# A change to a kernel

A Trainium2 kernel in Tile. Each change is traced through the code before it is run; then its result is given, and at the end why.

## The inputs

From the reference program:

~~~python
D_MODEL = 1024
BATCH = 1
SEQ = 512
DEPTH = 2
N_A = DEPTH // 2
N_B = DEPTH - N_A
EXPAND = 2
D_INNER = EXPAND * D_MODEL
SSM_HEAD_DIM = 64
SSM_HEADS = D_INNER // SSM_HEAD_DIM
N_GROUPS = 4
HEADS_PER_GROUP = SSM_HEADS // N_GROUPS
D_STATE = 128
CONV_K = 4
CONV_DIM = D_INNER + 2 * N_GROUPS * D_STATE
IN_PROJ_DIM = 2 * D_INNER + 2 * N_GROUPS * D_STATE + SSM_HEADS
CHUNK = 128
DT_MIN = 0.001
DT_MAX = 0.1
SB_HEAD_DIM = 64
SB_HEADS = D_MODEL // SB_HEAD_DIM
SB_WIDTH = SB_HEADS * SB_HEAD_DIM
SB_BLOCK = 128
PLE_DIM = 256
NORM_EPS = 1e-6
DEPTH_2 = 1
N_MEM = 256
GRID_W = 64
HY_W = 512
NA_HEADS = 8
NA_HEAD_DIM = 64
NA_W = NA_HEADS * NA_HEAD_DIM
NA_WIN_ROWS = 8
NA_WIN_COLS = 16
SC_W = 512
XA_HEADS = 4
XA_HEAD_DIM = D_MODEL // XA_HEADS
D_FF = 2816
HY_ORDER = 2
HY_EMB = 33
HY_HIDDEN = 64
HY_FAST_DECAY = 0.3
HY_SLOW_DECAY = 1.5
HY_TARGET = 1e-2
N_BRANCH = 3
EPS = 1e-6
PROJ_W = 3 * HY_W + 3 * NA_W + 3 * SC_W + N_BRANCH * D_MODEL
_drawn_inputs = setup_inputs
def setup_inputs(seed=0):
    out = dict(first_inputs(seed))
    for name, value in second_inputs(seed + 1).items():
        if name != "x":
            out[name + "_2"] = value
    return out
def setup_inputs(seed=0):
    import zlib
    import numpy as np
    out = dict(_drawn_inputs(seed))
    spreads = {}
    factors = {'m_conv_b': 4.257,
     'kv_norm': 3.125,
     'k_norm': 7.627,
     's_norm': 3.112,
     'q_norm': 6.162,
     'ple_norm': 4.375,
     'gate_bias_2': 49.919,
     'hy_b1_2': 8.0,
     'hy_b2_2': 24.091,
     'hy_freq_2': 22.553,
     'hy_bias_2': 7.847,
     'na_rpb_2': 180.493,
     'mem_norm_2': 16.272,
     'hy_w2_2': 2.707,
     'hy_w3_2': 2.679}
    for name, (base, spread) in spreads.items():
        noise = np.random.default_rng([zlib.crc32(name.encode()), seed]).standard_normal(out[name].shape)
        drawn = base * np.exp(spread * noise) if base else spread * noise
        out[name] = __import__('jax').numpy.asarray(drawn.astype(out[name].dtype))
    for name, factor in factors.items():
        out[name] = (out[name] * factor).astype(out[name].dtype)
    return out
~~~

## The kernel

This version passes the check below. Parts that the changes do not touch are left out, as marked.

~~~python
import math
from contextlib import ExitStack, contextmanager
import numpy as np
import concourse.bass as bass
import concourse.tile as tile
from concourse import mybir
F32 = mybir.dt.float32
F32R = mybir.dt.float32r
I32 = mybir.dt.int32
AF = mybir.ActivationFunctionType
ALU = mybir.AluOpType
AX = mybir.AxisListType
P = 128
T = 512
D = 1024
KC = D // P
EPS = 1e-6
UNIT = 1024
NEG = -1e30
MAGIC = 1.5 * 2.0 ** 23
TWO_PI = (6.28125, 0.0019350051879882812, 3.019916050561733e-07)
PI_BELOW = 3.1415925
LN_EXP_SET = 6
NA_START = (0, 64, 192, 256)
NA_CHUNKS = (((0, 0, 64), (1, 64, 128)), ((1, 0, 128), (2, 128, 128)),
             ((2, 0, 128), (3, 128, 128)), ((3, 64, 128), (4, 192, 64)))
NA_VTOK = ((0, 64), (64, 128), (192, 128), (320, 128), (448, 64))
FFG = (8, 8, 6)
def _cols(w, kc):
    k, n = w.shape
    return w.reshape(kc, P, n // P, P).transpose(2, 1, 0, 3).reshape(n // P, P, kc * P)
def _krows(w, c0, n):
    return w[c0 * P:(c0 + n) * P]
def _grouped(a, n):
    m, p, k = a.shape
    return a.reshape(m // n, n, p, k).transpose(0, 2, 1, 3).reshape(m // n, p, n * k)
def _vcols(w, g):
    return w[:, g * 512:(g + 1) * 512].reshape(4, 2, P, 512).transpose(0, 2, 1, 3).reshape(4, P, 1024)
def _unit_table(a):
    u = {}
    def put(kind, arrays):
        for i, m in enumerate(arrays):
            u[kind, i] = m
# ... lines 44 to 70 left out
N_UNITS = 297
PHASES = ("proj", "mamba", "ple0", "stick", "ple1", "filter", "mix", "wout", "mem", "cross", "ffn")
def _vec(v):
    v = np.asarray(v).reshape(-1, P)
    return np.ascontiguousarray(v.T)
def _params(a):
    parts = []
    def put(name, m):
        assert (name, m.shape[1]) == PARAMS[len(parts)]
        parts.append(m)
# ... lines 81 to 104 left out
    put("hyb", z)
    return np.concatenate(parts, 1)
def _consts():
    i = np.arange(P)
    ident = np.eye(P)
    ones = np.ones((P, P))
    tri = (i[:, None] <= i[None, :]).astype(float)
    strict = (i[:, None] < i[None, :]).astype(float)
    negtri = -(i[:, None] >= i[None, :]).astype(float)
    hs = np.zeros((P, 2))
    hs[:64, 0] = 1
    hs[64:, 1] = 1
    sgn = np.stack([(-1.0) ** i, -((-1.0) ** i)], 1)
    parts = [("ident", ident), ("ones", ones), ("tri", tri), ("strict", strict), ("dmask", (1 - strict) * NEG), ("negtri", negtri),
             ("negones", -ones), ("hs", hs), ("sgn", sgn)]
    at, n = {}, 0
    for k, m in parts:
        at[k] = (n, m.shape[1])
        n += m.shape[1]
    return np.concatenate([m for _, m in parts], 1).astype(np.float32), at
def _na_bias(rpb):
    heads = rpb.shape[0]
    c = np.arange(64)
    cs = np.clip(c - 8, 0, 48)
# ... lines 129 to 139 left out
def _hyena_consts():
    f32 = np.float32
    L = T
# ... lines 143 to 160 left out
def pack(a, order):
# ... lines 162 to 167 left out
    cst, _ = _consts()
# ... lines 169 to 174 left out
    w["par"] = par
    w["cst"] = cst
    w["nab"] = _na_bias(a["na_rpb_2"][0])
    w["hyz"] = zz
    w["hydec"] = dec
    w["hydft"] = dft
    hw = np.zeros((64, 128 + 2048), np.float32)
    hw[:33, :64] = a["hy_w1_2"][0]
    hw[:, 64:128] = a["hy_w2_2"][0]
    hw[:, 128:] = a["hy_w3_2"][0]
    w["hyw"] = hw
    w["hybias"] = np.ascontiguousarray(a["hy_bias_2"][0].reshape(1, 1024))
    return w
PARAMS = (("m_norm", 8), ("cw", 96), ("cb", 24), ("yg", 16), ("dsk", 16), ("kvn", 8), ("sn", 8), ("ple", 16),
          ("kn", 1), ("qn", 1), ("ng", 48), ("mn", 8), ("gb", 24), ("hyw", 36), ("scw", 12), ("fw", 132),
          ("dtb", 32), ("alog", 32), ("hyb", 4))
SHAPES = dict(wts=(N_UNITS, P, UNIT), xT=(P, KC, T), pT=(P, 2, 2, T), memT=(P, KC, 256), par=(P, sum(n for _, n in PARAMS)),
              cst=(P, 900), nab=(8, P, 1024), hyz=(33, 1024), hydec=(P, 4096), hydft=(P, 512), hyw=(64, 2176), hybias=(1, 1024))
def weave(main, side, rate=1.0):
    due = 0.0
    for _ in main:
        due += rate
        while due >= 1.0:
            due -= 1.0
            next(side, None)
    for _ in side:
        pass
def run(gen):
    for _ in gen:
        pass
def _inst(i):
    return getattr(i, "ins", i)
class Net:
    def __init__(self, ctx, tc, io, out):
# ... lines 209 to 211 left out
        pool = lambda n, b, **k: ctx.enter_context(tc.tile_pool(name=n, bufs=b, **k))
# ... lines 213 to 217 left out
        self.res = self.cpool.tile([P, KC, T], F32, tag="res", name="res")
        cst, par = io["cst"], io["par"]
        self.c = self.cpool.tile([P, cst.shape[1]], F32, tag="cst", name="cst")
        self.p = self.cpool.tile([P, par.shape[1]], F32, tag="par", name="par")
# ... lines 222 to 234 left out
    def phase(self, name, **banks):
        with self.tc.tile_pool(name=name, bufs=2) as self.php, \
                self.tc.tile_pool(name=name + "_ps", bufs=1, space=bass.MemoryType.PSUM) as self.ps:
            self.banks = banks
            yield
    def start(self, units):
        nc = self.nc
        self.pt0 = self.slot(8, F32)
        nc.sync.dma_start(self.pt0[:, :2], self.io["pT"][:, 0])
        for _ in range(units):
            self._load()
        for c in range(0, KC, 2):
            nc.sync.dma_start(self.res[:, c:c + 2], self.io["xT"][:, c:c + 2])
        nc.sync.dma_start(self.c, self.io["cst"])
        nc.sync.dma_start(self.p, self.io["par"])
        self.ident = self.cst("ident")
        self.ones = self.cst("ones")
    def halves(self):
        nc = self.nc
        self.half = self.cpool.tile([P, 24 + 24 * 5 + 16], F32, tag="half", name="half")
        nc.vector.tensor_scalar(self.half[:, 0:24], self.pv("gb", 0, 24), 0.5, None, ALU.mult)
        nc.vector.tensor_scalar(self.half[:, 24:120], self.pv("cw", 0, 96), 0.5, None, ALU.mult)
        nc.vector.tensor_scalar(self.half[:, 120:144], self.pv("cb", 0, 24), 0.5, None, ALU.mult)
        nc.vector.tensor_scalar(self.half[:, 144:160], self.pv("yg", 0, 16), 0.5, None, ALU.mult)
    def cst(self, k):
        o, n = self.c_at[k]
        return self.c[:, o:o + n]
    def pv(self, k, i=0, n=1):
        o = self.p_at[k] + i
        return self.p[:, o:o + n]
    def name(self, s):
        self.n += 1
        return f"{s}{self.n}"
    def tmp(self, tag, shape, bufs, dt=F32):
        return self.tp.tile(shape, dt, tag=tag, name=self.name(tag), bufs=bufs)
    def ptmp(self, tag, shape, bufs, dt=F32):
        return self.php.tile(shape, dt, tag=tag, name=self.name(tag), bufs=bufs)
    def t512(self):
        return self.tmp("t", [P, T], 5)
    def psum(self, tag):
        return self.ps.tile([P, T], F32, tag=tag, name=self.name(tag), bufs=self.banks[tag])
    def acc(self):
        return self.psum("acc")
    def pp(self):
        return self.psum("pp")
    def slot(self, i, dt=F32R, shape=(P, 4, T)):
        return self.act.tile(list(shape), dt, tag=f"s{i}", name=self.name(f"s{i}_"), bufs=1)
    def pair(self, i):
        return self.slot(2 * i), self.slot(2 * i + 1)
    def _load(self):
        i = self.next_load
        t = self.spool.tile([P, UNIT], F32, tag="raw", name=self.name("raw"), bufs=3)
        self.nc.sync.dma_start(t, self.io["wts"][i])
        self.raw[i] = t
        self.next_load += 1
    def _split(self):
        i = self.next_split
        while self.next_load <= i:
            self._load()
        t = self.raw.pop(i)
        h = self.spool.tile([P, UNIT], F32R, tag="wh", name=self.name("wh"), bufs=3)
        l = self.spool.tile([P, UNIT], F32R, tag="wl", name=self.name("wl"), bufs=3)
        for s in (slice(0, 512), slice(512, 1024)):
            self.nc.scalar.copy(h[:, s], t[:, s])
            self.nc.vector.tensor_sub(l[:, s], t[:, s], h[:, s].bitcast(F32))
        self.ready[i] = (h, l)
        self.next_split += 1
    def take(self, kind, i):
        n = len(self.order)
        self.order.append((kind, i))
        while self.next_load < min(n + 4, self.total):
            self._load()
        while self.next_split < min(n + 3, self.total):
            self._split()
        return self.ready.pop(n)
    def mm3(self, acc, wh, wl, xh, xl, start, stop):
        mm = self.nc.tensor.matmul
        mm(acc, wh, xh, start=start, stop=False)
        mm(acc, wh, xl, start=False, stop=False)
        mm(acc, wl, xh, start=False, stop=stop)
    def dense(self, acc, w, x, base=0, kc=KC, start=True, stop=True, c0=0):
        wh, wl = w
        for c in range(kc):
            s = slice(base + c * P, base + (c + 1) * P)
            xh, xl = x[c0 + c]
            self.mm3(acc, wh[:, s], wl[:, s], xh, xl, start and c == 0, stop and c == kc - 1)
    def split(self, hi, lo, src, scale=None):
        nc = self.nc
        if scale is None:
            nc.scalar.copy(hi, src)
            nc.vector.tensor_sub(lo, src, hi.bitcast(F32))
        else:
            nc.scalar.activation(hi, src, AF.Copy, scale=scale)
            nc.vector.scalar_tensor_tensor(lo, src, scale, hi.bitcast(F32), ALU.mult, ALU.subtract)
    def chunks(self, *pairs):
        return [(h[:, c], l[:, c]) for h, l in pairs for c in range(4)]
    def load_tables(self, index):
        def load():
            return self.nc.scalar.add_instruction(mybir.InstLoadActFuncSet(
                name=self.nc.get_next_instruction_name(), act_func_set_id=index, ins=[], outs=[],
                engine=mybir.EngineType.Activation))
        if self.last_table is None:
            self.table_load = load()
        else:
            with self.tc.issue_after(_inst(self.last_table)):
                self.table_load = load()
    def table_act(self, *a, **k):
        with self.tc.issue_after(_inst(self.table_load)):
            return self.nc.scalar.activation(*a, **k)
    def rsqrt(self, v, y):
        nc = self.nc
        t = self.tmp("rs_t", list(v.shape), 2)
        nc.vector.tensor_scalar(y.bitcast(I32), v.bitcast(I32), 1, None, ALU.logical_shift_right)
        nc.vector.tensor_scalar(y.bitcast(I32), y.bitcast(I32), -1, 0x5F3759DF, ALU.mult, ALU.add)
        nc.vector.tensor_scalar(v, v, -0.5, None, ALU.mult)
        for _ in range(3):
            nc.vector.tensor_mul(t, y, y)
            nc.vector.tensor_mul(t, t, v)
            nc.vector.scalar_tensor_tensor(y, t, 1.5, y, ALU.add, ALU.mult)
    def square_into(self, ssum, src, first, scale=1.0):
        nc = self.nc
        n = src.shape[-1]
        if first:
            nc.scalar.activation(ssum, src, AF.Square, scale=scale)
        else:
            t = self.t512()[:, :n]
            nc.scalar.activation(t, src, AF.Square, scale=scale)
            nc.vector.tensor_add(ssum, ssum, t)
    def norm_of(self, ssum, width, n=T, want_b=True):
        nc = self.nc
        k = n // P
        st = self.pp()
        for j in range(k):
            nc.tensor.matmul(st[:, 2 * j:2 * j + 2], ssum[:, j * P:(j + 1) * P], self.ones[:, :2], start=True, stop=True)
        v = self.tmp("nv", [P, 4], 2)
        nc.vector.tensor_scalar(v[:, :k], st[:, 0:2 * k].rearrange("p (j t) -> p j t", t=2)[:, :, 0], 1.0 / width, EPS, ALU.mult, ALU.add)
        rt = self.tmp("rt", [P, 4], 2)
        self.rsqrt(v[:, :k], rt[:, :k])
        rb = self.bcast(rt, n) if want_b else None
        return rt, rb
    def bcast(self, rt, n):
        nc = self.nc
        k = n // P
        bp = self.pp()
        for j in range(k):
            e = self.tmp("ex", [P, P], 2)
            nc.vector.tensor_scalar(e, self.ones, rt[:, j:j + 1], None, ALU.mult)
            nc.tensor.transpose(bp[:, j * P:(j + 1) * P], e, self.ident)
        rb = self.tmp("rb", [P, T], 2)
        nc.scalar.copy(rb[:, :n], bp[:, :n])
        return rb
    def proj(self, i):
        nc = self.nc
        if i == 0:
            raw, hi, lo = self.pt0, self.slot(9), self.slot(10)
        else:
            raw = None
            hi, lo = self.ptmp("pjh", [P, 2, T], 1, F32R), self.ptmp("pjl", [P, 2, T], 1, F32R)
        for c in range(2):
            if raw is None:
                r = self.t512()
                nc.sync.dma_start(r, self.io["pT"][:, i, c])
            else:
                r = raw[:, c]
            self.split(hi[:, c], lo[:, c], r)
        xs = [(hi[:, c], lo[:, c]) for c in range(2)]
        d = self.pj[i] = self.dram.tile([P, KC, T], F32, tag=f"pj{i}", name=f"pj{i}")
        for m in range(KC):
            if m % 4 == 0:
                w = self.take(f"pj{i}", m // 4)
            acc = self.acc()
            self.dense(acc, w, xs, base=(m % 4) * 256, kc=2)
            e = self.t512()
            nc.scalar.copy(e, acc)
            nc.sync.dma_start(d[:, m], e)
            yield
    def mamba(self):
        nc = self.nc
        V, S, TE = nc.vector, nc.scalar, nc.tensor
        ssum = self.tmp("ssum", [P, T], 1)
        for c in range(KC):
            self.square_into(ssum, self.res[:, c], c == 0)
        _, rb = self.norm_of(ssum, D)
        x0, x1 = self.pair(0), self.pair(1)
        xn = self.chunks(x0, x1)
        for c in range(KC):
            t = self.t512()
            V.scalar_tensor_tensor(t, self.res[:, c], self.pv("m_norm", c), rb, ALU.mult, ALU.mult)
            self.split(*xn[c], t)
        acc = self.acc()
# ... lines 425 to 431 left out
        for j in range(4):
            TE.transpose(tok[:, j * 32:(j + 1) * 32], dtT[:, j * P:(j + 1) * P], self.ident[:32, :32])
        sm = lambda tag: self.ptmp(tag, [P, P], 1)
        v4 = lambda t: t.rearrange("p (c h) -> p c h", c=4)
        big = self.t512()
        x, e, den, s_ = (big[:, k * P:(k + 1) * P] for k in range(4))
# ... lines 438 to 464 left out
        acD = self.dram.tile([P, P], F32, tag="acD", name="acD")
# ... lines 466 to 473 left out
        BC = [None] * 4
        def conv(acc, m, out):
            o = self.t512()
            wv = lambda j: self.half[:, 24 + j * 24 + m:24 + j * 24 + m + 1]
            S.activation(o, acc, AF.Identity, scale=wv(3), bias=self.half[:, 120 + m:121 + m])
            for j in (2, 1, 0):
                d = 3 - j
                V.scalar_tensor_tensor(o[:, d:], acc[:, :T - d], wv(j), o[:, d:], ALU.mult, ALU.add)
            t = self.t512()
            S.activation(t, o, AF.Tanh)
            V.scalar_tensor_tensor(out, t, 1.0, o, ALU.add, ALU.mult)
        def front(g):
            bt, ct = self.ptmp("bt", [P, T], 2), self.ptmp("ct", [P, T], 2)
            xsT[g] = self.slot(8 + g % 2, F32)
            for m, out in [(16 + g, bt), (20 + g, ct)] + [(4 * g + k, xsT[g][:, k]) for k in range(4)]:
                acc = self.acc()
                self.dense(acc, self.take("zx", 16 + m), xn)
                conv(acc, m, out)
            BC[g] = (bt, ct)
        def scan(g):
# ... lines 494 to 498 left out
            for c in range(4):
# ... lines 500 to 507 left out
                V.tensor_mul(cbm, cbp[:, :P], self.cst("tri"))
# ... lines 509 to 544 left out
                if c < 3:
# ... lines 546 to 548 left out
                    if state is None:
                        S.copy(new, up)
                    else:
                        V.tensor_tensor(h8(new), h8(state), b8(elast, c), ALU.mult)
                        V.tensor_add(new, new, up)
                    state = new
        ys = [None] * 4
        def gate(g):
            ssg = self.tmp("ssum", [P, T], 1)
            for k in range(4):
                acc = self.acc()
                self.dense(acc, self.take("zx", 4 * g + k), xn)
                th, zz = self.t512(), self.t512()
                S.activation(th, acc, AF.Tanh, scale=0.5)
                V.scalar_tensor_tensor(zz, th, 1.0, acc, ALU.add, ALU.mult)
                y = yT[g][:, k]
                V.scalar_tensor_tensor(y, xsT[g][:, k], self.pv("dsk", 4 * g + k), y, ALU.mult, ALU.add)
                V.tensor_mul(y, y, zz)
                self.square_into(ssg, y, k == 0, scale=0.5)
            _, rb = self.norm_of(ssg, 512)
            ys[g] = self.pair(2 + g % 2)
            for k in range(4):
                y = yT[g][:, k]
                V.scalar_tensor_tensor(y, y, self.half[:, 144 + 4 * g + k:145 + 4 * g + k], rb, ALU.mult, ALU.mult)
                self.split(ys[g][0][:, k], ys[g][1][:, k], y)
        def back(q, last=None):
            x = self.chunks(ys[q])
            for m in range(KC):
                if m % 2 == 0:
                    w = self.take(f"mo{q}", m // 2)
                acc = self.acc()
                self.dense(acc, w, x, base=(m % 2) * 512, kc=4)
                V.tensor_add(self.res[:, m], self.res[:, m], acc)
                if last:
                    last(m)
# ... lines 584 to 600 left out
    def norm_start(self, outs):
        self.nssum = self.tmp("ssum", [P, T], 1)
        self.nouts = [(g, o, self.chunks(*[self.pair(s) for s in slots])) for g, o, slots in outs]
    def norm_chunk(self, m):
        self.square_into(self.nssum, self.res[:, m], m == 0)
        for g, o, ch in self.nouts:
            self.split(*ch[m], self.res[:, m], scale=self.pv(g, o + m))
    def norm_all(self, outs):
        self.norm_start(outs)
        for m in range(KC):
            self.norm_chunk(m)
    def ple(self, i, nxt):
        nc = self.nc
        x = self.nouts[0][2]
        rt, rb = self.norm_of(self.nssum, D)
        self.norm_start(nxt)
        for m in range(KC):
            e = self.ptmp("x", [P, T], 3 if i == 0 else 2)
            nc.sync.dma_start(e, self.pj[i][:, m])
            acc = self.acc()
            self.dense(acc, self.take(f"pg{i}", m), x)
            t = self.t512()
            nc.vector.tensor_mul(t, acc, rb)
            self.last_table = nc.scalar.activation(t, t, AF.Tanh, scale=0.5)
            nc.vector.scalar_tensor_tensor(t, t, 1.0, e, ALU.add, ALU.mult)
            nc.vector.scalar_tensor_tensor(self.res[:, m], t, 0.5, self.res[:, m], ALU.mult, ALU.add)
            self.norm_chunk(m)
    def head_norm(self, acc, rt, gain, out):
        nc = self.nc
        nc.scalar.copy(out, acc)
        sq = self.t512()
        nc.scalar.activation(sq, acc, AF.Square)
        st = self.pp()
        for j in range(4):
            nc.tensor.matmul(st[:, 2 * j:2 * j + 2], sq[:, j * P:(j + 1) * P], self.cst("hs"), start=True, stop=True)
        v = self.tmp("hv", [P, 4, 2], 2)
        rb2 = lambda t: t.unsqueeze(2).to_broadcast([P, 4, 2])
        nc.vector.tensor_tensor(v, st[:, :8].rearrange("p (j h) -> p j h", h=2), rb2(self.r2), ALU.mult)
        nc.vector.tensor_scalar(v, v, 1.0 / 64, EPS, ALU.mult, ALU.add)
        r = self.tmp("hr", [P, 4, 2], 2)
        self.rsqrt(v, r)
        nc.vector.tensor_tensor(r, r, rb2(rt), ALU.mult)
        nc.vector.tensor_copy(sq.rearrange("p (g d) -> p g d", d=64), r.rearrange("p j h -> p (j h)").unsqueeze(2).to_broadcast([P, 8, 64]))
        bp = self.pp()
        for j in range(4):
            nc.tensor.transpose(bp[:, j * P:(j + 1) * P], sq[:, j * P:(j + 1) * P], self.ident)
        nc.vector.scalar_tensor_tensor(out, bp, gain, out, ALU.mult, ALU.mult)
    def stick_kv(self):
        nc = self.nc
        V, S, TE = nc.vector, nc.scalar, nc.tensor
        x = self.nouts[0][2]
        rt, rb = self.norm_of(self.nssum, D)
        self.r2 = self.tmp("r2", [P, 4], 1)
        V.tensor_mul(self.r2, rt, rt)
        qg = self.tmp("qg", [P, 1], 1)
        V.tensor_scalar(qg, self.pv("qn"), 0.125, None, ALU.mult)
        vt = self.vt = [self.slot(0, F32), self.slot(1, F32)]
        for g in range(2):
            accs = [self.psum("acc"), self.psum("acc"), self.psum("acc"), self.psum("pp")]
            for u in range(4):
                wh, wl = self.take(f"v{g}", u)
                for j in range(4):
                    for c in range(2):
                        xh, xl = x[2 * u + c]
                        tk = slice(j * P, (j + 1) * P)
                        ws = slice(c * 512, c * 512 + 512)
                        first, last = u == 0 and c == 0, u == 3 and c == 1
                        TE.matmul(accs[j], xh[:, tk], wh[:, ws], start=first, stop=False)
                        TE.matmul(accs[j], xl[:, tk], wh[:, ws], start=False, stop=False)
                        TE.matmul(accs[j], xh[:, tk], wl[:, ws], start=False, stop=last)
                yield
            for j in range(4):
                S.activation(vt[g][:, j], accs[j], AF.Copy, scale=rt[:, j:j + 1])
        kn = self.kn = [self.slot(2, F32), self.slot(3, F32)]
        for i in range(8):
            acc = self.acc()
            self.dense(acc, self.take("k", i), x)
            self.head_norm(acc, rt, self.pv("kn"), kn[i // 4][:, i % 4])
            yield
        self.rt, self.rb, self.qgain = rt, rb, qg
        xs = self.xs = self.chunks(self.pair(2), self.pair(3))
        for c in range(KC):
            self.split(*xs[c], self.res[:, c], scale=self.pv("sn", c))
    def stick_att(self, nxt):
        nc = self.nc
        V, S, TE = nc.vector, nc.scalar, nc.tensor
        self.load_tables(LN_EXP_SET)
        self.rounded = {}
        for k in ("negtri", "negones"):
            t = self.ptmp(k, [P, P], 1, F32R)
            S.copy(t, self.cst(k))
            self.rounded[k] = t
        rt, rb, qg, kn, vt = self.rt, self.rb, self.qgain, self.kn, self.vt
        xs = self.xs
        qn, gs = {}, {}
        def q_tile(i):
            acc = self.acc()
            self.dense(acc, self.take("q", i), xs)
            qn[i] = self.ptmp("x", [P, T], 2)
            self.head_norm(acc, rt, qg, qn[i])
        def g_tile(i):
            acc = self.acc()
            self.dense(acc, self.take("g", i), xs)
            z, t = self.ptmp("gs", [P, T], 2), self.t512()
            V.tensor_mul(z, acc, rb)
            self.table_act(t, z, AF.Exp, scale=-1.0)
            self.table_act(t, t, AF.Ln, bias=1.0)
            self.table_act(t, t, AF.Exp, scale=-1.0)
            V.tensor_mul(z, z, t)
            gs[i] = z
        oc = self.chunks(self.pair(4))
        spare = (self.slot(10, shape=(P, 4 * T)), self.slot(11, shape=(P, 4 * T)))
        parts = {}
        at = 0
        for b in range(4):
            m = max(T - b * P, 256)
            parts[0, b] = (self.ptmp(f"sh{b}", [P, m], 1, F32R), self.ptmp(f"sl{b}", [P, m], 1, F32R))
            parts[1, b] = tuple(q[:, at:at + m] for q in spare)
            at += m
# ... lines 720 to 749 left out
                    V.tensor_add(dg, dg, self.cst("dmask"))
# ... lines 751 to 774 left out
        def out_half(hf, last=None):
            for m in range(KC):
                if m % 2 == 0:
                    w = self.take(f"so{hf}", m // 2)
                acc = self.acc()
                self.dense(acc, w, oc, base=(m % 2) * 512, kc=4, c0=4 * hf)
                V.tensor_add(self.res[:, m], self.res[:, m], acc)
                if last:
                    last(m)
# ... lines 784 to 801 left out
    def sine(self, out, x, k):
        nc = self.nc
        V = nc.vector
        V.tensor_scalar(k, x, 1.0 / (2 * math.pi), MAGIC, ALU.mult, ALU.add)
        V.tensor_scalar(k, k, MAGIC, None, ALU.subtract)
        for c in TWO_PI:
            V.scalar_tensor_tensor(x, k, -c, x, ALU.mult, ALU.add)
        V.tensor_scalar(x, x, PI_BELOW, -PI_BELOW, ALU.min, ALU.max)
        self.last_table = nc.scalar.activation(out, x, AF.Sin)
    def dft(self):
        raw = self.t512()[:, :256]
        self.nc.sync.dma_start(raw, self.io["hydft"][:, :256])
        h, l = self.ptmp("dfth", [P, 256], 1, F32R), self.ptmp("dftl", [P, 256], 1, F32R)
        self.split(h, l, raw)
        return h, l
    def filters(self):
        nc = self.nc
        V, S, TE = nc.vector, nc.scalar, nc.tensor
        w = self.ptmp("fw", [64, 128], 1)
        nc.sync.dma_start(w, self.io["hyw"][:, :128])
        w3 = self.slot(8, F32, (64, 2048))
        nc.sync.dma_start(w3, self.io["hyw"][:, 128:])
        zb = self.slot(11, F32, (64, 2, 1024))
        z, bias = zb[:, 0], zb[:1, 1]
        nc.sync.dma_start(z[:33], self.io["hyz"])
        nc.sync.dma_start(bias, self.io["hybias"])
        fh, fl = self.dft()
        hb = lambda i: self.pv("hyb", i)[:64]
        hs = self.slot(9, F32, (64, 2, 1024))
        xk = self.slot(10, F32, (64, 2, 1024))
        x, h1, h2 = xk[:, 0], hs[:, 0], hs[:, 1]
        for layer, (src, k, wc, dst) in enumerate(((z, 33, 0, h1), (h1, 64, 64, h2))):
            for n in range(2):
                ps = self.psum("fa")
                cs = slice(n * 512, n * 512 + 512)
                TE.matmul(ps[:64], w[:k, wc:wc + 64], src[:k, cs], start=True, stop=True)
                V.tensor_scalar(x[:, cs], ps[:64], hb(layer), hb(2 + layer), ALU.add, ALU.mult)
            self.sine(dst, x, xk[:, 1])
            yield
        self.spec = []
        for o in range(2):
            d = self.dram.tile([P, 7, 2, T], F32, tag=f"spec{o}", name=f"spec{o}")
            prev = None
            for p in range(8):
                ps = self.psum("fa")
                col = (1024 if p < 4 else 0) + o * 512
                TE.matmul(ps, h2[:, p * P:(p + 1) * P], w3[:, col:col + 512], start=True, stop=True)
                seg = self.ptmp("fd", [P, T], 2)
                nc.sync.dma_start(seg, self.io["hydec"][:, p * T:(p + 1) * T])
                V.tensor_mul(seg, ps, seg)
                if p == 4:
                    V.tensor_add(seg[:1], seg[:1], bias[:, o * 512:o * 512 + 512])
                sh, sl = self.ptmp("fsh", [P, T], 2, F32R), self.ptmp("fsl", [P, T], 2, F32R)
                self.split(sh, sl, seg)
                cur = []
                for r in range(2):
                    a = self.psum("fb")
                    cs = slice(r * P, r * P + P)
                    self.mm3(a, fh[:, cs], fl[:, cs], sh, sl, True, True)
                    cur.append(a)
                if prev is not None:
                    t = self.ptmp("ft", [P, 2, T], 1)
                    sg = self.cst("sgn")
                    V.scalar_tensor_tensor(t[:, 0], prev[:, 1], sg[:, 1:2], cur[0], ALU.mult, ALU.add)
                    V.scalar_tensor_tensor(t[:, 1], prev[:, 0], sg[:, 0:1], cur[1], ALU.mult, ALU.add)
                    nc.sync.dma_start(d[:, p - 1], t)
                if p < 7:
                    prev = self.ptmp("fp", [P, 2, T], 2)
                    S.copy(prev[:, 0], cur[0])
                    S.copy(prev[:, 1], cur[1])
                yield
            self.spec.append(d)
    def conv3(self, src, wname, m, n, out=None):
        nc = self.nc
        o = self.t512() if out is None else out
        wv = lambda j: self.pv(wname, j * n + m)
        nc.scalar.activation(o, src, AF.Copy, scale=wv(1))
        nc.vector.scalar_tensor_tensor(o[:, 1:], src[:, :T - 1], wv(0), o[:, 1:], ALU.mult, ALU.add)
        nc.vector.scalar_tensor_tensor(o[:, :T - 1], src[:, 1:], wv(2), o[:, :T - 1], ALU.mult, ALU.add)
        return o
    def mix_front(self):
        nc = self.nc
        V, S, TE = nc.vector, nc.scalar, nc.tensor
        _, rb = self.norm_of(self.nssum, D)
        self.xd = self.dram.tile([P, KC, T], F32, tag="xd", name="xd")
        xn = self.mx = self.chunks(self.pair(2), self.pair(3))
        for c in range(KC):
            nc.sync.dma_start(self.xd[:, c], self.res[:, c])
            t = self.t512()
            V.scalar_tensor_tensor(t, self.res[:, c], self.pv("ng", c), rb, ALU.mult, ALU.mult)
            self.split(*xn[c], t)
        def tile_(i):
            acc = self.acc()
            self.dense(acc, self.take("in", i), xn)
            return acc
        if self.with_mem:
            run(self.mem_keys())
        rc = lambda ap: ap.rearrange("p (r c) -> p c r", c=64)
        cr = lambda ap: ap.rearrange("p (c r) -> p c r", r=8)
        vt = [self.ptmp(f"nv{k}", [n, T], 1) for k, (_, n) in enumerate(NA_VTOK)]
        for m in range(4):
            acc = tile_(20 + m)
# ... lines 904 to 975 left out
        def hyena_in(m):
            acc = tile_(m)
            o = self.conv3(acc, "hyw", m, 12)
            ps = self.pp()
            for j in range(4):
                TE.transpose(ps[:, j * P:(j + 1) * P], o[:, j * P:(j + 1) * P], self.ident)
            src = ps.rearrange("p (j c) -> p j c", j=4)
            cs = slice((m % 4) * P, (m % 4 + 1) * P)
            if m < 4:
                self.split(self.hv[0][:, :, cs], self.hv[1][:, :, cs], src)
            else:
                S.copy(self.x1[:, :, cs], src)
        def rest(i):
            if i < 3:
                yield from qk(i + 1)
            for m in ((0,), (1, 2), (3, 4), (5, 6, 7))[i]:
                hyena_in(m)
                yield
# ... lines 994 to 996 left out
    def softmax(self, s, scale, out):
        nc = self.nc
        V = nc.vector
        two = lambda t: t.rearrange("p (e k) -> p e k", e=2)
        mx, sm = self.tmp("mx", [P, 2], 2), self.tmp("sm", [P, 2], 2)
        V.tensor_reduce(mx, two(s), axis=AX.X, op=ALU.max)
# ... lines 1003 to 1011 left out
    def gate(self, b, m, out):
        acc = self.acc()
        self.dense(acc, self.take("in", 36 + 8 * b + m), self.mx)
        self.nc.scalar.activation(out, acc, AF.Tanh, scale=0.5, bias=self.half[:, 8 * b + m:8 * b + m + 1])
    def join(self, b, m, th, w, y, first):
        nc = self.nc
        acc = self.acc()
        self.dense(acc, w, y, base=(m % 2) * 512, kc=4)
        if first:
            nc.vector.scalar_tensor_tensor(self.res[:, m], th, 1.0, acc, ALU.add, ALU.mult)
        else:
            nc.vector.scalar_tensor_tensor(th, th, 1.0, acc, ALU.add, ALU.mult)
            nc.vector.tensor_add(self.res[:, m], self.res[:, m], th)
    def mix_dense(self):
        nc = self.nc
        V, S = nc.vector, nc.scalar
        def tile_(i):
            acc = self.acc()
            self.dense(acc, self.take("in", i), self.mx)
            return acc
# ... lines 1032 to 1045 left out
        def branch(b, y, first):
            for m in range(KC):
                th = self.ptmp("d", [P, T], 3)
                self.gate(b, m, th)
                if m % 2 == 0:
                    w = self.take(f"br{b}", m // 2)
                self.join(b, m, th, w, y, first)
                yield
        yield from branch(2, self.yc, True)
        for m in range(4):
            self.conv3(tile_(8 + m), "hyw", 8 + m, 12, out=self.x2[:, m])
# ... lines 1057 to 1062 left out
    def hyena(self):
        nc = self.nc
        V, S, TE = nc.vector, nc.scalar, nc.tensor
# ... lines 1066 to 1070 left out
        def forward(src):
            for j in range(4):
                for r, dst in ((0, zr), (1, zi)):
                    a = self.pp()
                    cs = slice(r * P, r * P + P)
                    self.mm3(a, fh[:, cs], fl[:, cs], src[0][:, j], src[1][:, j], True, True)
                    S.copy(dst[:, j], a)
                yield
# ... lines 1079 to 1121 left out
    def mix_back(self):
        weave(self.mix_dense(), self.hyena(), 1.3)
        mg = self.mg = self.chunks(self.pair(1), self.pair(2))
        for m in range(KC):
            if m % 2 == 0:
                w = self.take("br0", m // 2)
            self.join(0, m, self.tha[m // 4][:, m % 4], w, self.ya, False)
            self.split(*mg[m], self.res[:, m], scale=0.5)
    def wout(self, nxt):
        ot = [self.slot(10, F32), self.slot(11, F32)]
        self.out_dense("wo", ot, self.mg)
        return self.post_norm(ot, 8, nxt, self.xd)
    def out_dense(self, kind, ot, x):
        self.ossum = self.ptmp("ossum", [P, T], 1)
        for m in range(KC):
            acc = self.acc()
            self.dense(acc, self.take(kind, m), x)
            o = ot[m // 4][:, m % 4]
            self.nc.scalar.copy(o, acc)
            self.square_into(self.ossum, o, m == 0)
    def post_norm(self, ot, gain, nxt, xd=None):
        nc = self.nc
        _, rb = self.norm_of(self.ossum, D)
        yield
        if nxt is not None:
            self.norm_start(nxt)
        for m in range(KC):
            src = self.res[:, m]
            if xd is not None:
                src = self.ptmp("xd", [P, T], 3)
                nc.sync.dma_start(src, xd[:, m])
            t = self.t512()
            nc.vector.scalar_tensor_tensor(t, ot[m // 4][:, m % 4], self.pv("ng", gain + m), rb, ALU.mult, ALU.mult)
            nc.vector.tensor_add(self.res[:, m], src, t)
            if nxt is not None:
                self.norm_chunk(m)
            else:
                nc.sync.dma_start(self.out[:, m], self.res[:, m])
            yield
    def mem_prep(self):
        nc = self.nc
        raw = self.slot(3, F32, (P, KC, 256))
        nc.sync.dma_start(raw, self.io["memT"])
        ssum = self.t512()[:, :256]
        for c in range(KC):
            self.square_into(ssum, raw[:, c], c == 0)
        _, rb = self.norm_of(ssum, D, n=256)
        self.mn_d = self.dram.tile([P, KC, 256], F32, tag="mn", name="mn")
        for c in range(KC):
            nc.vector.scalar_tensor_tensor(raw[:, c], raw[:, c], self.pv("mn", c), rb[:, :256], ALU.mult, ALU.mult)
        nc.sync.dma_start(self.mn_d, raw)
    def mem_load(self, hi, lo, src):
        for q in range(4):
            t = self.t512()
            cs = slice(q * T, (q + 1) * T)
            self.nc.sync.dma_start(t, src[:, cs])
            self.split(hi[:, cs], lo[:, cs], t)
    def mem_parts(self, a, b):
        sh = (P, KC * 256)
        mh, ml = self.slot(a, shape=sh), self.slot(b, shape=sh)
        self.mem_load(mh, ml, self.mn_d.rearrange("p c m -> p (c m)"))
        return mh.rearrange("p (c m) -> p c m", c=KC), ml.rearrange("p (c m) -> p c m", c=KC)
    def mem_keys(self):
        nc = self.nc
        mh, ml = self.mem_parts(0, 1)
        yield
        self.km_d = self.dram.tile([P, KC * 256], F32, tag="km", name="km")
        for m in range(KC):
            acc = self.acc()
            self.dense(acc[:, :256], self.take("mk", m), [(mh[:, c], ml[:, c]) for c in range(KC)])
            t = self.t512()[:, :256]
            nc.scalar.copy(t, acc[:, :256])
            nc.sync.dma_start(self.km_d[:, m * 256:(m + 1) * 256], t)
            yield
    def mem_values(self):
        TE = self.nc.tensor
# ... lines 1198 to 1216 left out
        sh = (P, KC * 256)
        kh, kl = self.slot(0, shape=sh), self.slot(1, shape=sh)
        self.mem_load(kh, kl, self.km_d)
        self.km = tuple(t.rearrange("p (c m) -> p c m", c=KC) for t in (kh, kl))
    def cross(self, nxt):
        nc = self.nc
        V, S, TE = nc.vector, nc.scalar, nc.tensor
        x = self.nouts[0][2]
        _, rb = self.norm_of(self.nssum, D)
        op_ = [self.pair(3), self.pair(5)]
        oc = self.chunks(*op_)
        for n in range(4):
            qh, ql = self.ptmp("cqh", [P, 2, T], 2, F32R), self.ptmp("cql", [P, 2, T], 2, F32R)
            for d in range(2):
                acc = self.acc()
                self.dense(acc, self.take("xq", 2 * n + d), x)
                t = self.t512()
                V.tensor_mul(t, acc, rb)
                self.split(qh[:, d], ql[:, d], t)
            pm = [self.psum("pt"), self.psum("pt")]
            for t2 in range(2):
# ... lines 1238 to 1243 left out
                for e in range(2):
                    tk = slice((2 * t2 + e) * P, (2 * t2 + e + 1) * P)
                    for mc in range(2):
                        TE.transpose(pm[mc][:, tk], pr[:, e * 256 + mc * P:e * 256 + (mc + 1) * P], self.ident)
            ph, pl = self.ptmp("cph", [P, 2, T], 1, F32R), self.ptmp("cpl", [P, 2, T], 1, F32R)
            for mc in range(2):
# ... lines 1250 to 1257 left out
        self.out_dense("xo", ot, oc)
        run(self.post_norm(ot, 24, nxt))
    def ffn(self):
        nc = self.nc
        V, S, TE = nc.vector, nc.scalar, nc.tensor
        x = self.nouts[0][2]
        _, rb = self.norm_of(self.nssum, D)
        ot = self.ptmp("fot", [P, KC, T], 1)
        self.ossum = self.ptmp("ossum", [P, T], 1)
        homes = ((4, 5), (3, 0), (4, 5))
        def up(m):
            acc = self.acc()
            self.dense(acc, self.take("up", m), x)
            u = self.ptmp("fu", [P, T], 2)
            V.tensor_mul(u, acc, rb)
            return self.conv3(u, "fw", m, 44, out=self.ptmp("fo", [P, T], 4))
        def down(g, y):
            for m in range(KC):
                acc = self.acc()
                self.dense(acc, self.take(f"dn{g}", m), y, kc=FFG[g])
                o = ot[:, m]
                if g == 0:
                    S.copy(o, acc)
                else:
                    V.tensor_add(o, o, acc)
                if g == len(FFG) - 1:
                    self.square_into(self.ossum, o, m == 0)
# ... lines 1285 to 1300 left out
    def store(self):
        for c in range(KC):
            self.nc.sync.dma_start(self.out[:, c], self.res[:, c])
# ... lines 1304 to 1361 left out
def kernel(**inputs):
# ... lines 1363 to 1365 left out
    io = {k: nc.dram_tensor(f"in_{k}", s, F32, kind="ExternalInput").ap() for k, s in SHAPES.items()}
    out = nc.dram_tensor("out_0_dram", (P, KC, T), F32, kind="ExternalOutput").ap()
# ... lines 1368 to 1372 left out
    got = r.results[0]["out_0_dram"]
    return np.ascontiguousarray(got.transpose(2, 1, 0).reshape(1, T, D))
~~~

## The check

Each version is built for the chip and then run in the instruction-level simulator with its race detector on. The run must end, and the outputs must be finite and agree with the reference within bounds. A version can fail by a data race, a semaphore race, a deadlock, NaN or inf, wrong values, a read of memory that it has not written, or a refusal by the build. The simulator fills memory that was never written with NaN and refuses most reads of bytes that still belong to an earlier tile. Tile gives a tile its slot at its first write; tiles of one tag take their slots in the order in which the code first writes them, while other ready work may be reordered; a deadlock over slots is found when the kernel is built.

## Change 1, to the kernel above

~~~diff
--- before.py
+++ after.py
@@ -21,6 +21,7 @@
 TWO_PI = (6.28125, 0.0019350051879882812, 3.019916050561733e-07)
 PI_BELOW = 3.1415925
 LN_EXP_SET = 6
+ROOT_GUESS = float(0x5F3759DF - 2 ** 22 - 2 ** 30)
 NA_START = (0, 64, 192, 256)
 NA_CHUNKS = (((0, 0, 64), (1, 64, 128)), ((1, 0, 128), (2, 128, 128)),
              ((2, 0, 128), (3, 128, 128)), ((3, 64, 128), (4, 192, 64)))
@@ -115,7 +116,7 @@
     hs[:64, 0] = 1
     hs[64:, 1] = 1
     sgn = np.stack([(-1.0) ** i, -((-1.0) ** i)], 1)
-    parts = [("ident", ident), ("ones", ones), ("tri", tri), ("strict", strict), ("dmask", (1 - strict) * NEG), ("negtri", negtri),
+    parts = [("ident", ident), ("ones", ones), ("tri", tri), ("dmask", (1 - strict) * NEG), ("negtri", negtri),
              ("negones", -ones), ("hs", hs), ("sgn", sgn)]
     at, n = {}, 0
     for k, m in parts:
@@ -189,7 +190,7 @@
           ("kn", 1), ("qn", 1), ("ng", 48), ("mn", 8), ("gb", 24), ("hyw", 36), ("scw", 12), ("fw", 132),
           ("dtb", 32), ("alog", 32), ("hyb", 4))
 SHAPES = dict(wts=(N_UNITS, P, UNIT), xT=(P, KC, T), pT=(P, 2, 2, T), memT=(P, KC, 256), par=(P, sum(n for _, n in PARAMS)),
-              cst=(P, 900), nab=(8, P, 1024), hyz=(33, 1024), hydec=(P, 4096), hydft=(P, 512), hyw=(64, 2176), hybias=(1, 1024))
+              cst=(P, 772), nab=(8, P, 1024), hyz=(33, 1024), hydec=(P, 4096), hydft=(P, 512), hyw=(64, 2176), hybias=(1, 1024))
 def weave(main, side, rate=1.0):
     due = 0.0
     for _ in main:
@@ -341,16 +342,14 @@
     def table_act(self, *a, **k):
         with self.tc.issue_after(_inst(self.table_load)):
             return self.nc.scalar.activation(*a, **k)
-    def rsqrt(self, v, y):
-        nc = self.nc
-        t = self.tmp("rs_t", list(v.shape), 2)
-        nc.vector.tensor_scalar(y.bitcast(I32), v.bitcast(I32), 1, None, ALU.logical_shift_right)
-        nc.vector.tensor_scalar(y.bitcast(I32), y.bitcast(I32), -1, 0x5F3759DF, ALU.mult, ALU.add)
-        nc.vector.tensor_scalar(v, v, -0.5, None, ALU.mult)
-        for _ in range(3):
-            nc.vector.tensor_mul(t, y, y)
-            nc.vector.tensor_mul(t, t, v)
-            nc.vector.scalar_tensor_tensor(y, t, 1.5, y, ALU.add, ALU.mult)
+    def rsqrt(self, h, y):
+        V = self.nc.vector
+        t = self.tmp("rs_t", list(h.shape), 2)
+        V.tensor_scalar(y.bitcast(I32), h.bitcast(I32), -0.5, ROOT_GUESS, ALU.mult, ALU.add)
+        for c in (1.501, 1.50000075):
+            V.tensor_mul(t, y, y)
+            V.tensor_mul(t, t, h)
+            V.scalar_tensor_tensor(y, t, c, y, ALU.add, ALU.mult)
     def square_into(self, ssum, src, first, scale=1.0):
         nc = self.nc
         n = src.shape[-1]
@@ -360,29 +359,22 @@
             t = self.t512()[:, :n]
             nc.scalar.activation(t, src, AF.Square, scale=scale)
             nc.vector.tensor_add(ssum, ssum, t)
-    def norm_of(self, ssum, width, n=T, want_b=True):
+    def norm_of(self, ssum, width, n=T):
         nc = self.nc
         k = n // P
         st = self.pp()
         for j in range(k):
             nc.tensor.matmul(st[:, 2 * j:2 * j + 2], ssum[:, j * P:(j + 1) * P], self.ones[:, :2], start=True, stop=True)
         v = self.tmp("nv", [P, 4], 2)
-        nc.vector.tensor_scalar(v[:, :k], st[:, 0:2 * k].rearrange("p (j t) -> p j t", t=2)[:, :, 0], 1.0 / width, EPS, ALU.mult, ALU.add)
+        nc.vector.tensor_scalar(v[:, :k], st[:, 0:2 * k].rearrange("p (j t) -> p j t", t=2)[:, :, 0], -0.5 / width, -0.5 * EPS, ALU.mult, ALU.add)
         rt = self.tmp("rt", [P, 4], 2)
         self.rsqrt(v[:, :k], rt[:, :k])
-        rb = self.bcast(rt, n) if want_b else None
-        return rt, rb
-    def bcast(self, rt, n):
-        nc = self.nc
-        k = n // P
         bp = self.pp()
         for j in range(k):
-            e = self.tmp("ex", [P, P], 2)
-            nc.vector.tensor_scalar(e, self.ones, rt[:, j:j + 1], None, ALU.mult)
-            nc.tensor.transpose(bp[:, j * P:(j + 1) * P], e, self.ident)
+            nc.tensor.matmul(bp[:, j * P:(j + 1) * P], rt[:, j:j + 1].to_broadcast([P, P]), self.ident, start=True, stop=True)
         rb = self.tmp("rb", [P, T], 2)
         nc.scalar.copy(rb[:, :n], bp[:, :n])
-        return rb
+        return v, rt, rb
     def proj(self, i):
         nc = self.nc
         if i == 0:
@@ -414,7 +406,7 @@
         ssum = self.tmp("ssum", [P, T], 1)
         for c in range(KC):
             self.square_into(ssum, self.res[:, c], c == 0)
-        _, rb = self.norm_of(ssum, D)
+        _, _, rb = self.norm_of(ssum, D)
         x0, x1 = self.pair(0), self.pair(1)
         xn = self.chunks(x0, x1)
         for c in range(KC):
@@ -565,7 +557,7 @@
                 V.scalar_tensor_tensor(y, xsT[g][:, k], self.pv("dsk", 4 * g + k), y, ALU.mult, ALU.add)
                 V.tensor_mul(y, y, zz)
                 self.square_into(ssg, y, k == 0, scale=0.5)
-            _, rb = self.norm_of(ssg, 512)
+            _, _, rb = self.norm_of(ssg, 512)
             ys[g] = self.pair(2 + g % 2)
             for k in range(4):
                 y = yT[g][:, k]
@@ -612,7 +604,7 @@
     def ple(self, i, nxt):
         nc = self.nc
         x = self.nouts[0][2]
-        rt, rb = self.norm_of(self.nssum, D)
+        _, _, rb = self.norm_of(self.nssum, D)
         self.norm_start(nxt)
         for m in range(KC):
             e = self.ptmp("x", [P, T], 3 if i == 0 else 2)
@@ -625,7 +617,7 @@
             nc.vector.scalar_tensor_tensor(t, t, 1.0, e, ALU.add, ALU.mult)
             nc.vector.scalar_tensor_tensor(self.res[:, m], t, 0.5, self.res[:, m], ALU.mult, ALU.add)
             self.norm_chunk(m)
-    def head_norm(self, acc, rt, gain, out):
+    def head_norm(self, acc, gain, out):
         nc = self.nc
         nc.scalar.copy(out, acc)
         sq = self.t512()
@@ -634,24 +626,21 @@
         for j in range(4):
             nc.tensor.matmul(st[:, 2 * j:2 * j + 2], sq[:, j * P:(j + 1) * P], self.cst("hs"), start=True, stop=True)
         v = self.tmp("hv", [P, 4, 2], 2)
-        rb2 = lambda t: t.unsqueeze(2).to_broadcast([P, 4, 2])
-        nc.vector.tensor_tensor(v, st[:, :8].rearrange("p (j h) -> p j h", h=2), rb2(self.r2), ALU.mult)
-        nc.vector.tensor_scalar(v, v, 1.0 / 64, EPS, ALU.mult, ALU.add)
+        nc.vector.scalar_tensor_tensor(v, st[:, :8].rearrange("p (j h) -> p j h", h=2), -0.5 / 64,
+                                       self.head_eps.unsqueeze(2).to_broadcast([P, 4, 2]), ALU.mult, ALU.add)
         r = self.tmp("hr", [P, 4, 2], 2)
         self.rsqrt(v, r)
-        nc.vector.tensor_tensor(r, r, rb2(rt), ALU.mult)
-        nc.vector.tensor_copy(sq.rearrange("p (g d) -> p g d", d=64), r.rearrange("p j h -> p (j h)").unsqueeze(2).to_broadcast([P, 8, 64]))
         bp = self.pp()
         for j in range(4):
-            nc.tensor.transpose(bp[:, j * P:(j + 1) * P], sq[:, j * P:(j + 1) * P], self.ident)
+            nc.tensor.matmul(bp[:, j * P:(j + 1) * P], r[:, j].unsqueeze(2).to_broadcast([P, 2, 64]), self.ident, start=True, stop=True)
         nc.vector.scalar_tensor_tensor(out, bp, gain, out, ALU.mult, ALU.mult)
     def stick_kv(self):
         nc = self.nc
         V, S, TE = nc.vector, nc.scalar, nc.tensor
         x = self.nouts[0][2]
-        rt, rb = self.norm_of(self.nssum, D)
-        self.r2 = self.tmp("r2", [P, 4], 1)
-        V.tensor_mul(self.r2, rt, rt)
+        v, rt, rb = self.norm_of(self.nssum, D)
+        self.head_eps = self.tmp("he", [P, 4], 1)
+        V.tensor_scalar(self.head_eps, v, EPS, None, ALU.mult)
         qg = self.tmp("qg", [P, 1], 1)
         V.tensor_scalar(qg, self.pv("qn"), 0.125, None, ALU.mult)
         vt = self.vt = [self.slot(0, F32), self.slot(1, F32)]
@@ -675,9 +664,9 @@
         for i in range(8):
             acc = self.acc()
             self.dense(acc, self.take("k", i), x)
-            self.head_norm(acc, rt, self.pv("kn"), kn[i // 4][:, i % 4])
-            yield
-        self.rt, self.rb, self.qgain = rt, rb, qg
+            self.head_norm(acc, self.pv("kn"), kn[i // 4][:, i % 4])
+            yield
+        self.rb, self.qgain = rb, qg
         xs = self.xs = self.chunks(self.pair(2), self.pair(3))
         for c in range(KC):
             self.split(*xs[c], self.res[:, c], scale=self.pv("sn", c))
@@ -690,14 +679,14 @@
             t = self.ptmp(k, [P, P], 1, F32R)
             S.copy(t, self.cst(k))
             self.rounded[k] = t
-        rt, rb, qg, kn, vt = self.rt, self.rb, self.qgain, self.kn, self.vt
+        rb, qg, kn, vt = self.rb, self.qgain, self.kn, self.vt
         xs = self.xs
         qn, gs = {}, {}
         def q_tile(i):
             acc = self.acc()
             self.dense(acc, self.take("q", i), xs)
             qn[i] = self.ptmp("x", [P, T], 2)
-            self.head_norm(acc, rt, qg, qn[i])
+            self.head_norm(acc, qg, qn[i])
         def g_tile(i):
             acc = self.acc()
             self.dense(acc, self.take("g", i), xs)
@@ -882,7 +871,7 @@
     def mix_front(self):
         nc = self.nc
         V, S, TE = nc.vector, nc.scalar, nc.tensor
-        _, rb = self.norm_of(self.nssum, D)
+        _, _, rb = self.norm_of(self.nssum, D)
         self.xd = self.dram.tile([P, KC, T], F32, tag="xd", name="xd")
         xn = self.mx = self.chunks(self.pair(2), self.pair(3))
         for c in range(KC):
@@ -1141,7 +1130,7 @@
             self.square_into(self.ossum, o, m == 0)
     def post_norm(self, ot, gain, nxt, xd=None):
         nc = self.nc
-        _, rb = self.norm_of(self.ossum, D)
+        _, _, rb = self.norm_of(self.ossum, D)
         yield
         if nxt is not None:
             self.norm_start(nxt)
@@ -1165,7 +1154,7 @@
         ssum = self.t512()[:, :256]
         for c in range(KC):
             self.square_into(ssum, raw[:, c], c == 0)
-        _, rb = self.norm_of(ssum, D, n=256)
+        _, _, rb = self.norm_of(ssum, D, n=256)
         self.mn_d = self.dram.tile([P, KC, 256], F32, tag="mn", name="mn")
         for c in range(KC):
             nc.vector.scalar_tensor_tensor(raw[:, c], raw[:, c], self.pv("mn", c), rb[:, :256], ALU.mult, ALU.mult)
@@ -1222,7 +1211,7 @@
         nc = self.nc
         V, S, TE = nc.vector, nc.scalar, nc.tensor
         x = self.nouts[0][2]
-        _, rb = self.norm_of(self.nssum, D)
+        _, _, rb = self.norm_of(self.nssum, D)
         op_ = [self.pair(3), self.pair(5)]
         oc = self.chunks(*op_)
         for n in range(4):
@@ -1261,7 +1250,7 @@
         nc = self.nc
         V, S, TE = nc.vector, nc.scalar, nc.tensor
         x = self.nouts[0][2]
-        _, rb = self.norm_of(self.nssum, D)
+        _, _, rb = self.norm_of(self.nssum, D)
         ot = self.ptmp("fot", [P, KC, T], 1)
         self.ossum = self.ptmp("ossum", [P, T], 1)
         homes = ((4, 5), (3, 0), (4, 5))
~~~

### Trace

1. Hunks in order.
- Constants: `ROOT_GUESS` is added as a Python float.
- `_consts`: the table entry `("strict", strict)` is dropped. `SHAPES["cst"]` goes from 900 to 772 columns.
- `rsqrt(h, y)`: one integer-view affine replaces a shift plus an affine. The `-0.5` multiply goes, and two steps replace three. Tags `rs_t`, the caller's `nv`/`hv`, and `rt`/`hr`.
- `norm_of`: writes a pre-multiplied statistic. `bcast`, tag `ex` and the transposes go, and fp32 matmuls with a broadcast stationary operand write `bp` (tag `pp`). It returns three values.
- `mamba`, `gate`, `ple`, `mix_front`, `post_norm`, `mem_prep`, `cross`, `ffn`: unpacking changes.
- `head_norm`: loses `rt`, reads `self.head_eps`, and uses matmuls with a `[P, 2, 64]` broadcast stationary operand.
- `stick_kv`, `stick_att`: tag `r2` becomes `he`, and `self.rt` goes.

2. Constant width. The old parts are ident, ones, tri, strict, dmask, negtri, negones = 7·128 = 896, plus hs 2 and sgn 2 = 900. The new width is 6·128 + 4 = 772, which matches `cst=(P, 772)`. `dmask` still uses the Python array `strict`, which `_consts` still computes. The tile `self.c` is `[P, cst.shape[1]]`, and offsets come from `c_at` by name. Does any line read `cst("strict")`? The printed readers name ident, ones, tri, dmask, hs, sgn, negtri and negones. Parts of scan, stick_att and attend are left out, so the printed lines show no reader and nothing more can be said.

3. Sign and scale of the statistic. `norm_of` writes `st * (-0.5/width) + (-0.5*EPS)`, so h = -0.5·v with v = mean square + EPS. Old `rsqrt` formed the same -0.5·v itself before the steps. Every caller of `rsqrt` in print is `norm_of` or `head_norm`, and both now pass h.

4. The first guess. Is the bit arithmetic right on a negative h? The sign bit makes the int32 view bits(v/2) − 2^31 = bits(v) − 2^23 − 2^31. Times −0.5 this is −bits(v)/2 + 2^22 + 2^30. Adding `0x5F3759DF - 2 ** 22 - 2 ** 30` leaves 0x5F3759DF − bits(v)/2, the usual guess.

For v = 1, bits = 1065353216. The view is −1090519040, half negated is 545259520, and adding 519526879 gives 1064786399, which is 0x3F7759DF, about 0.966. The correct root is 1, so the error is −3.4%.

5. Rounding in that instruction. The Trainium skill's VectorE page says the engine computes in fp32 and converts integers, exact only below 2^24. The view is about 1.1e9 in size, so it rounds to multiples of 128 or 64. The sum is rounded similarly. A displacement of about 128 in the bit pattern is about 128/2^23 = 1.5e-5 relative, far below 3.4%. The result is about 1.06e9, below 2^31, so it fits int32. The immediates −0.5 and 519526879.0 are fp32 whatever the tensor dtype, so the fraction is not lost. `mult` and `add` are arithmetic, so raw-bit mode is not involved.

6. Are two steps enough? One plain step maps error e to about −1.5e², so ±3.4% gives a range of −1.75e-3 to 0. The constant 1.501 adds about +1e-3 relative, giving roughly −0.8e-3 to +1e-3. The second step gives −1.5e-6 to 0, and 1.50000075 shifts it by +0.75e-6, so about ±0.8e-6. At v = 1 with y = 0.966: y² = 0.9332, t = −0.4666, y becomes 1.0344·0.966 = 0.99924. Next t = −0.49924, the factor is 1.00076, and y is 0.99999988. That is close to fp32 level, so it cannot plausibly exceed a bound by itself.

7. Extent of writes. For n = 512, k = 4, so `v[:, :4]` and `rt[:, :4]` are whole. For `mem_prep` n = 256, k = 2. Only columns 0..1 of v, rt and t are written, and the loop reads `rt[:, j:j+1]` for j = 0, 1. `rb[:, :256]` alone is copied and read. The caller ignores v. In `stick_kv` the whole v is read with k = 4, so nothing unwritten is read. `rsqrt` no longer overwrites h, so v still holds −0.5·(ms+EPS) there.

8. The broadcast in `norm_of`. The matmul computes lhsT.T @ rhs. The stationary operand is lhsT[p, m] = rt[p, j] for all m, and rhs is the identity. Then out[m, n] = Σ_p rt[p]·I[p, n] = rt[n], the same as the old transpose of `ones * rt`. The other terms are finite values times 0, so no NaN arises from finite rt. Partition dim 0 steps one row, and the free step is 0 over 128. The encoding is step/count pairs, and the Trainium skill gives a weight-column step range that includes 0, although that range is for fast weight load, which fp32 does not use. Output `bp[:, j*128:(j+1)*128]` is 512 fp32 in one bank at j = 3.

9. Flags. Four matmuls with `start=True, stop=True` go into one bank. The PSUM page says such a start clears bits, not data, and nothing accumulates later, so columns from j = 0 survive j = 3. The dtype is fp32 on both sides: rt and `self.ident` are F32.

10. `head_norm` algebra. Old: rt / sqrt(st·rt²/64 + EPS) = 1/sqrt(st/64 + EPS/rt²), and 1/rt² = ms + EPS. New h = st·(−0.5/64) + head_eps, with head_eps = v·EPS = −0.5·(ms+EPS)·EPS. So h = −0.5·(st/64 + EPS·(ms+EPS)). It agrees, and the separate multiply by rt is rightly gone. The smallest |h| is near 0.5e-12, a normal number and nonzero.

11. Operands of the new `scalar_tensor_tensor`: in0 is `st[:, :8]` in PSUM as [P, 4, 2], and in1 is head_eps [P, 4] in SBUF broadcast to [P, 4, 2]. There is one PSUM input and an SBUF output, with starts at partition 0. That is within VectorE's rules.

12. The head broadcast: `r[:, j]` is [P, 2], then [P, 2, 1], then [P, 2, 64] with steps 1 and 0, count 128. Column index m = h·64 + d, so out[h·64+d, n] = r[n, j, h]. Old `sq` column g·64+d with g = 2j+h, transposed in blocks of 128, gave the same. Would a three-dimensional stationary operand be refused? Operand encoding allows several free dims (a 4-D layout), and partitions come from dim 0. The free count, 128, equals the output partitions. The Trainium skill states no two-dimension limit; whether the builder compares shapes more strictly is not visible. This stays a residual risk.

13. Lifetimes. `he` is a bufs=1 tile written once in `stick_kv` before any `head_norm`. It is read from there through `q_tile` in `stick_att`, exactly as `r2` was. `nv` has 2 slots and v's last reader is the next instruction after `norm_of`. `rt` is now read only in `stick_kv`, shorter than before. `r` (`hr`) gains PE readers in place of the copy, released after four matmuls that wait on nothing later. No cycle over slots appears.

14. Removed waits: DVE writes to `ex` and `sq` fed PE before, and now PE waits on `rt` or `r` directly. Tile derives this from the tile access. `sq` is now read last by the statistics matmuls. Printed unpackings all take three values, and both `head_norm` calls drop `rt`. The `self.r2` and `self.rt` readers in print are gone.

15. Weighing. The algebra, widths, extents and lifetimes all close. The riskiest new access is the stationary operand `r[:, j].unsqueeze(2).to_broadcast([P, 2, 64])`. Its element count of 128 and dim-0 partition step fit the operand rules, and a build refusal is the main alternative. An unseen `cst("strict")` reader comes second. The forecast is a pass.

Verdict before the run: it passes the check (chance of passing: 83 in 100).

### Result

The version was refused by the build.

~~~text
AssertionError: matmul: the stationary operand (lhsT) lowers to [[8, 128], [1, 2], [0, 64]], which must be a [K, M] pattern with exactly one free dimension (got 3 dims including the partition dim); slice or rearrange lhsT so its free dims merge (the compiler back end: "RHS AP can only have one free dimension")
  line 1313, in emit: weave(net.stick_kv(), net.filters() if has("filter") else iter(()), 1.2)
  line 196, in weave: for _ in main:
  line 667, in stick_kv: self.head_norm(acc, self.pv("kn"), kn[i // 4][:, i % 4])
  line 635, in head_norm: nc.tensor.matmul(bp[:, j * P:(j + 1) * P], r[:, j].unsqueeze(2).to_broadcast([P, 2, 64]), self.ident, start=True, stop=True)
~~~

## Trying a fix

Step 12 raised this very operand: `r[:, j].unsqueeze(2).to_broadcast([P, 2, 64])` is the message's `[[8, 128], [1, 2], [0, 64]]`. Steps 1 and 0 cannot merge, so two free dimensions reach a stationary operand allowed one. The repair can materialise those 128 columns; `sq` already has room.

~~~diff
--- before.py
+++ after.py
@@ -631,7 +631,8 @@
         r = self.tmp("hr", [P, 4, 2], 2)
         self.rsqrt(v, r)
+        nc.vector.tensor_copy(sq.rearrange("p (g d) -> p g d", d=64), r.rearrange("p j h -> p (j h)").unsqueeze(2).to_broadcast([P, 8, 64]))
         bp = self.pp()
         for j in range(4):
-            nc.tensor.matmul(bp[:, j * P:(j + 1) * P], r[:, j].unsqueeze(2).to_broadcast([P, 2, 64]), self.ident, start=True, stop=True)
+            nc.tensor.matmul(bp[:, j * P:(j + 1) * P], sq[:, j * P:(j + 1) * P], self.ident, start=True, stop=True)
         nc.vector.scalar_tensor_tensor(out, bp, gain, out, ALU.mult, ALU.mult)
     def stick_kv(self):
~~~

Each stationary slice of `sq` is now 128 adjacent columns, one free dimension. The copy writes all 512 columns after the statistics matmuls have read them, which Tile orders from the tile accesses, and adds no tile. The zero-step operand in `norm_of` has one free dimension and was traced before this point. What remains is a later refusal, a stale call in a left-out line, or values from the new root. Chance of passing: 85 in 100.

The patched version passed the check.

The run confirms that the build accepts the 128 adjacent columns of `sq` and that the outputs agree within bounds; the patched version was not run on a chip. For the check, the patch cures the fault. It gives up one part of the change: the `tensor_copy` into `sq` is back in `head_norm`, while the matmul and the dropped multiply by `rt` stay. No run tested either edit alone. The copy was one way, not the only one: two matmuls for each block of 128, each with one column of `r` broadcast to 64 columns, would also have one free dim per stationary operand; that form was not run.

## Why change 1 failed

Two free dims of more than one element each merge into one only when the outer step equals the inner step times the inner count. Here that product is 0 · 64 = 0 against an outer step of 1. The limit of one free dimension comes from the message. Before the change, the `tensor_copy` wrote the values out and the transposes took plain column slices of `sq`, so no stationary operand in `head_norm` had two free dims.

On a chip. The build refuses this version, so no program exists and nothing reaches a chip.

The trace in hindsight. Step 12 went wrong. It asked the right question, "Would a three-dimensional stationary operand be refused?", then answered from the general 4-D operand layout and the element count of 128. That layout describes engine operands at large. It was assumed to hold for the weight operand without a look at how the steps 1 and 0 combine.

The printed code gave a strong hint. The old `head_norm` spent a `tensor_copy` into `sq` before its transposes. The Trainium skill's TensorE page counts the stationary operand in columns and speaks of one step between columns, which fits a single free dim.

Step 15 repeated the misjudgement: it let the element count and the dim-0 partition step, which "fit the operand rules", stand for the whole access, though it did name a build refusal as the main alternative.

Step 8 holds: its operand has one free dim, and the patched version passed with it.

To carry over. When a change feeds a view, broadcast or not, straight to a matmul as the stationary operand, write out its step/count pairs and confirm the free dims merge into one; a step-1 dim followed by a step-0 dim, each of more than one element, does not.
